# A change to a kernel

A Trainium2 kernel in Tile. Each change is traced through the code before it is run; then its result is given, and at the end why.

## The inputs

From the reference program:

~~~python
D_MODEL = 1024
BATCH = 1
SEQ = 1024
DEPTH = 2
CTX_LEN = 256
GRID_W = 64
Q_BLOCK = 128
ROPE_BASE = 10000.0
EPS = 1e-6
GQA_HEADS = 8
GQA_KV_HEADS = 2
GQA_HEAD_DIM = 64
MLA_HEADS = 8
MLA_Q_RANK = 256
MLA_KV_RANK = 128
MLA_NOPE_DIM = 64
MLA_ROPE_DIM = 32
MLA_V_DIM = 64
ATTN_WIDTH = GQA_HEADS * GQA_HEAD_DIM + MLA_HEADS * MLA_V_DIM
ATTN_SPLITS = (GQA_HEADS * GQA_HEAD_DIM, GQA_KV_HEADS * GQA_HEAD_DIM, GQA_KV_HEADS * GQA_HEAD_DIM,
               MLA_Q_RANK, MLA_KV_RANK, MLA_ROPE_DIM, ATTN_WIDTH)
ATTN_IN = (GQA_HEADS + 2 * GQA_KV_HEADS) * GQA_HEAD_DIM + MLA_Q_RANK + MLA_KV_RANK + MLA_ROPE_DIM + ATTN_WIDTH
HY_WIDTH = D_MODEL
HY_ORDER = 2
HY_SHORT = 3
HY_BANDS = 16
HY_EMB = 1 + 2 * HY_BANDS
HY_FFN = 64
HY_FAST_DECAY = 0.3
HY_SLOW_DECAY = 1.5
HY_DECAY_TARGET = 1e-2
kernel_name = "hybrid_gqa_mla_hyena_prefix_dit"
~~~

The reference program's inputs, by name, type and shape:

~~~text
x: float32 [1, 1024, 1024]
c: float32 [1, 1024]
ctx: float32 [1, 256, 1024]
c_ctx: float32 [1024]
ada_w: float32 [2, 1024, 3072]
ada_b: float32 [2, 3072]
norm_w: float32 [2, 1024]
attn_w_in: float32 [1, 1024, 2208]
attn_q_norm: float32 [1, 64]
attn_k_norm: float32 [1, 64]
mla_q_norm: float32 [1, 256]
mla_kv_norm: float32 [1, 128]
mla_w_uq: float32 [1, 256, 768]
mla_w_ukv: float32 [1, 128, 1024]
attn_w_out: float32 [1, 1024, 1024]
hy_w_in: float32 [1, 1024, 4096]
hy_conv_w: float32 [1, 3, 3072]
hy_conv_b: float32 [1, 3072]
hy_ffn_w1: float32 [1, 33, 64]
hy_ffn_b1: float32 [1, 64]
hy_ffn_w2: float32 [1, 64, 64]
hy_ffn_b2: float32 [1, 64]
hy_ffn_w3: float32 [1, 64, 4096]
hy_ffn_b3: float32 [1, 4096]
hy_freq: float32 [1, 64]
hy_skip: float32 [1, 2, 1024]
hy_w_out: float32 [1, 1024, 1024]
final_norm_w: float32 [1024]
~~~

## The kernel

This version passes the check below. Parts that the changes do not touch are left out, as marked.

~~~python
from contextlib import ExitStack
import numpy as np
import concourse.bass as bass
import concourse.tile as tile
from concourse import mybir
F32 = mybir.dt.float32
F32R = mybir.dt.float32r
AF = mybir.ActivationFunctionType
ALU = mybir.AluOpType
AX = mybir.AxisListType
PSUM = bass.MemoryType.PSUM
DRAM = bass.MemoryType.DRAM
P = 128
D = 1024
T = 1024
NT = 8
NC = 2
NK = 8
KEYS = 1280
# ... lines 20 to 22 left out
PI_IN = 3.1415925
C1 = 6.28125
C2 = 0.0019350051879882812
C3 = 3.0198372195022047e-07
MAGIC = 12582912.0
class Ctx:
    pass
class Streams:
    def __init__(self):
        self.now = 0.0
        self.live = []
        self.n = 0
    def add(self, prio, gen, delay=0.0):
        self.live.append([prio, self.n, gen, self.now + delay, None])
        self.n += 1
    def step(self, s):
        try:
            r = next(s[2])
        except StopIteration:
            self.live.remove(s)
            return
        if callable(r):
            s[4] = r
            s[3] = self.now
        else:
            self.now += r[0]
            s[3] = self.now + r[1]
    def run(self):
        while self.live:
            for s in self.live:
                if s[4] is not None and s[4]():
                    s[4] = None
                    s[3] = max(s[3], self.now)
            ok = [s for s in self.live if s[4] is None]
            if not ok:
                raise RuntimeError("streams wait for each other")
            go = [s for s in ok if s[3] <= self.now]
            if go:
                self.step(min(go, key=lambda s: s[:2]))
            else:
                self.now = min(s[3] for s in ok)
def mm3(nc, ps, lh, ll, rh, rl, start, stop):
    nc.tensor.matmul(ps, lh, rh, start=start, stop=False)
    nc.tensor.matmul(ps, lh, rl, start=False, stop=False)
    nc.tensor.matmul(ps, ll, rh, start=False, stop=stop)
def f(ap):
    return ap.bitcast(F32)
def backbone(tc, I, out, dbg=None):
    nc = tc.nc
    es = ExitStack()
    def pool(name, side="left", **k):
        return tc.tile_pool(name=name, bufs=1, side=side, reuse_waits="tile", **k)
    def dump(name, ap):
        if dbg is not None and name in dbg:
            nc.sync.dma_start(dbg[name], ap)
    psum = es.enter_context(tc.tile_pool(name="psum", bufs=1, space=PSUM))
    dram = es.enter_context(tc.tile_pool(name="dram", bufs=1, space=DRAM))
    cp = es.enter_context(pool("const"))
    cnt = [0]
    def nm(s):
        cnt[0] += 1
        return f"{s}_{cnt[0]}"
    def pw():
        return psum.tile([P, 1024], F32, tag="w", bufs=2, name=nm("pw"))
    psel = [0]
    def pq():
        psel[0] = (psel[0] + 1) % 4
        return psum.tile([P, 512], F32, tag="ttcv"[psel[0]], bufs=(2, 2, 1, 1)[psel[0]], name=nm("pq"))
    x1d = dram.tile([NT, P, D], F32, tag="x1d", name="x1d")
    Kd = dram.tile([2, NT, P, 2048], F32, tag="Kd", name="Kd")
    zd = dram.tile([NT, P, T], F32, tag="zd", name="zd")
    gbd = dram.tile([2, D], F32, tag="gbd", name="gbd")
    ident = cp.tile([P, P], F32, tag="ident", name="ident")
    nc.sync.dma_start(ident, I["ident"])
    ones = cp.tile([P, P], F32, tag="ones", name="ones")
    nc.vector.memset(ones, 1.0)
    eps = cp.tile([P, 1], F32, tag="eps", name="eps")
    nc.vector.memset(eps, EPS)
    def colvec(pl, src, n, name):
        t = pl.tile([P, n], F32, tag=name, name=name)
        nc.scalar.dma_start(t, src.rearrange("(k p) -> p k", p=P))
        return t
    def rstd_of(pl, ssq, n, d, name):
        s = pl.tile([P, n], F32, tag="rs_s", bufs=3, name=nm(name))
        nc.scalar.activation(s, ssq, AF.Sqrt, bias=eps, scale=1.0 / d)
# ... lines 108 to 172 stand in the diff
        for k in range(NK):
            ps = pq()
            for i, t in enumerate(xr):
                nc.tensor.transpose(ps[:, i * P:(i + 1) * P], t[:, k * P:(k + 1) * P], ident)
            hv = hi[:, k, t0:t0 + W]
            nc.scalar.activation(hv, ps[:, :W], AF.Identity, bias=S[:, k:k + 1], scale=A[:, k:k + 1])
            raw = pl.tile([P, W], F32, tag="mraw", bufs=2, name=nm("mraw"))
            nc.vector.tensor_scalar(raw, ps[:, :W], A[:, k:k + 1], S[:, k:k + 1], ALU.mult, ALU.add)
            nc.gpsimd.tensor_tensor(lo[:, k, t0:t0 + W], raw, f(hv), ALU.subtract)
    def sum_sq(pl, xt, bufs=3):
        ssq = pl.tile([P, 1], F32, tag="ssq", bufs=4, name=nm("ssq"))
        xr = pl.tile([P, D], F32, tag="xr", bufs=bufs, name=nm("xr"))
        nc.scalar.activation(xr, xt, AF.Square, accum_out=ssq)
        return xr, rstd_of(pl, ssq, 1, D, "rx")
    def normalise(pl, xt, bufs=3):
        xr, r = sum_sq(pl, xt, bufs)
        nc.gpsimd.tensor_scalar(xr, xt, r, 0.0, ALU.mult, ALU.add)
        return xr
    ph = ExitStack()
    hp = ph.enter_context(pool("h", "right"))
    h0h = hp.tile([P, NK, T], F32R, tag="h0h", name="h0h")
    h0l = hp.tile([P, NK, T], F32R, tag="h0l", name="h0l")
    phx = ExitStack()
# ... lines 196 to 351 stand in the diff
    ckl = ckp.tile([P, KEYS], F32R, tag="ckl", name="ckl")
    kpe = ckp.tile([P, KEYS], F32R, tag="kpe", name="kpe")
    gt_es = ExitStack()
    gtp = gt_es.enter_context(pool("gate"))
    gT = gtp.tile([P, NK, T], F32, tag="gT", name="gT")
    pp_es = ExitStack()
    pp = pp_es.enter_context(pool("pout"))
    NKT = NC + NT
    pA = pp.tile([P, NKT, 288], F32, tag="pA", name="pA")
    pB = pp.tile([P, NKT, 128], F32, tag="pB", name="pB")
    pC = pp.tile([P, NT, 256], F32, tag="pC", name="pC")
    pD = pp.tile([P, NT, 512], F32, tag="pD", name="pD")
    win = I["attn_w_in"][0].rearrange("(k p) n -> p k n", p=P)
    chunks = [(288, [(512, 768, 0), (1152, 1184, 256)], [(pA, 0, 0, 288)]),
# ... lines 366 to 373 stand in the diff
        if flip[0]:
            nc.scalar.copy(dst, src)
        else:
            nc.vector.tensor_copy(dst, src)
    def banks4():
        flip[0] ^= 1
        if flip[0]:
            return [pq() for _ in range(4)]
        return [ps[:, c:c + 512] for ps in (pw(), pw()) for c in (0, 512)]
    wp_es = [None, None]
    halves = {}
    def load_half(ci, hf):
        w, cols, _ = chunks[ci]
        if hf == 0 and ci == 0:
            wp_es[0] = ExitStack()
            wp_es[1] = wp_es[0].enter_context(pool("wa"))
        wp = wp_es[1]
        W = 320
        wh = wp.tile([P, 4, W], F32R, tag="wh", bufs=3, name=nm("wh"))
        wl = wp.tile([P, 4, W], F32R, tag="wl", bufs=3, name=nm("wl"))
        for k in range(4):
# ... lines 395 to 397 left out
            nc.scalar.copy(wh[:, k, :w], r[:, :w])
            nc.gpsimd.tensor_tensor(wl[:, k, :w], r[:, :w], f(wh[:, k, :w]), ALU.subtract)
        halves[ci, hf] = (wh, wl)
    def in_chunks():
        load_half(0, 0)
        load_half(0, 1)
        for ci in range(4):
            w, _, outs = chunks[ci]
            tiles = ([("x", t) for t in range(NC)] if ci < 2 else []) + [("l", t) for t in range(NT)]
# ... lines 407 to 409 left out
            for gi, g in enumerate(groups):
# ... lines 411 to 433 left out
    def gates():
        with pool("wg") as wp:
            wt = {}
            def load(i):
                if i < 8:
                    r = wp.tile([P, NK, P], F32, tag="wr", bufs=2, name=nm("wr"))
                    nc.sync.dma_start(r, win[:, :, 1184 + i * P:1184 + (i + 1) * P])
                    wh = wp.tile([P, NK, P], F32R, tag="wh", bufs=2, name=nm("wh"))
                    wl = wp.tile([P, NK, P], F32R, tag="wl", bufs=2, name=nm("wl"))
                    nc.scalar.copy(wh, r)
                    nc.gpsimd.tensor_tensor(wl, r, f(wh), ALU.subtract)
                    wt[i] = wh, wl
# ... lines 446 to 460 left out
    def rope(rp, dst, x, n, h, C_, S_, hq):
# ... lines 462 to 464 left out
        for hf in range(2):
            b_ = 2 * hq * hf
# ... lines 467 to 472 left out
    def sumsq(rp, ss, x, m, d):
        sq = rp.tile([P, 1280], F32, tag="rt1", bufs=1, name=nm("hsq"))[:, :m * d].rearrange("p (m e) -> p m e", e=d)
        nc.scalar.activation(sq.rearrange("p m e -> p (m e)") if len(x.shape) == 2 else sq, x, AF.Square)
        nc.vector.tensor_reduce(ss, sq, AX.X, ALU.add)
    def elementwise():
# ... lines 478 to 486 left out
        for n_ in ("q", "k"):
# ... lines 488 to 503 left out
        sq = rp.tile([P, 1280], F32, tag="rt1", bufs=1, name=nm("hsq")).rearrange("p (t e) -> p t e", e=128)
# ... lines 505 to 507 left out
        sq = rp.tile([P, 1280], F32, tag="rt1", bufs=1, name=nm("hsq")).rearrange("p (t e) -> p t e", e=128)
# ... lines 509 to 519 left out
        nc.vector.tensor_tensor(pB, pB, rk[:, 20:30].unsqueeze(2).to_broadcast([P, NKT, 128]), ALU.mult)
        done.add("ckv")
        yield 0, 1.5
        nc.vector.tensor_tensor(x4[:, 0:2], x4[:, 0:2], wvs["k"][:, 0].unsqueeze(1).unsqueeze(1).to_broadcast([P, 2, 2, 64]), ALU.mult)
        rope(rp, x4[:, 2:], x4[:, 2:], NT, 2, tbk[:, 0], tbk[:, 1], 16)
        yield 0, 5.0
        xp_ = pA[:, 2:, 256:288].unsqueeze(2)
        rope(rp, xp_, xp_, NT, 1, csK[:, 0], csK[:, 1], 8)
        yield 0, 3.0
        done.add("kpe")
        yield lambda: ("chunk", 3) in done
        ss2 = rp.tile([P, 72], F32, tag="ssq2", name="ssq2")
        for tg in range(4):
            sq = rp.tile([P, 1280], F32, tag="rt1", bufs=1, name=nm("hsq"))[:, :1024].rearrange("p (t e) -> p t e", e=512)
            nc.scalar.activation(sq, pD[:, 2 * tg:2 * tg + 2], AF.Square)
            nc.vector.tensor_reduce(ss2[:, 16 * tg:16 * tg + 16], sq.rearrange("p t (h e) -> p (t h) e", e=64), AX.X, ALU.add)
            yield 0, 2.6
        for tg in range(2):
            sq = rp.tile([P, 1280], F32, tag="rt1", bufs=1, name=nm("hsq"))[:, :1024].rearrange("p (t e) -> p t e", e=256)
            nc.scalar.activation(sq, pC[:, 4 * tg:4 * tg + 4], AF.Square)
            nc.vector.tensor_reduce(ss2[:, 64 + 4 * tg:68 + 4 * tg], sq, AX.X, ALU.add)
            yield 0, 2.6
        r2 = rp.tile([P, 72], F32, tag="rq2", name="rq2")
        nc.scalar.activation(r2[:, 0:64], ss2[:, 0:64], AF.Sqrt, bias=eps, scale=1.0 / 64)
        nc.scalar.activation(r2[:, 64:72], ss2[:, 64:72], AF.Sqrt, bias=eps, scale=1.0 / 256)
        nc.vector.reciprocal(r2, r2)
        yield 0, 0.5
        for tg in range(4):
            x4 = pD[:, 2 * tg:2 * tg + 2].rearrange("p t (h e) -> p t h e", e=64)
            r4 = r2[:, 16 * tg:16 * tg + 16].rearrange("p (t h) -> p t h", h=8)
            nc.vector.tensor_tensor(x4, x4, r4.unsqueeze(3).to_broadcast([P, 2, 8, 64]), ALU.mult)
            yield 0, 1.5
            rope(rp, x4, x4, 2, 8, cs[:, 0, 2 * tg:2 * tg + 2], cs[:, 1, 2 * tg:2 * tg + 2], 16)
            yield 0, 4.5
        for tg in range(2):
            nc.vector.tensor_tensor(pC[:, 4 * tg:4 * tg + 4], pC[:, 4 * tg:4 * tg + 4],
                                    r2[:, 64 + 4 * tg:68 + 4 * tg].unsqueeze(2).to_broadcast([P, 4, 256]), ALU.mult)
            yield 0, 1.5
        done.add("rope")
    KB3 = ((0, 4), (4, 8), (8, 10))
    def latents():
        yield lambda: "ckv" in done
        yield 0, 2.0
        for t0, t1 in KB3:
            c = slice(t0 * P, t1 * P)
            W = (t1 - t0) * P
            ps = pq()
            for i in range(t0, t1):
                nc.tensor.transpose(ps[:, (i - t0) * P:(i - t0 + 1) * P], pB[:, i], ident)
            nc.scalar.copy(ckh[:, c], ps[:, :W])
            nc.vector.tensor_tensor(ckl[:, c], ps[:, :W], f(ckh[:, c]), ALU.subtract)
            yield 0.43, 2.0
        yield lambda: "kpe" in done
        yield 0, 4.0
        for t0, t1 in KB3:
            c = slice(t0 * P, t1 * P)
            W = (t1 - t0) * P
            ps = pq()
            for i in range(t0, t1):
                nc.tensor.transpose(ps[0:32, (i - t0) * P:(i - t0 + 1) * P], pA[:, i, 256:288], ident)
            nc.scalar.copy(kpe[0:32, c], ps[0:32, :W])
            nc.vector.tensor_tensor(kpe[32:64, c], ps[0:32, :W], f(kpe[0:32, c]), ALU.subtract)
            yield 0.43, 2.0
    S.add(10, in_chunks(), 0)
    S.add(1, elementwise(), 0)
    S.add(2, latents(), 0)
    with tc.manual_schedule(engines=ENG):
        S.run()
    rp_es.close()
    ph.close()
    dump("gT", gT)
    at_es = ExitStack()
    qp = at_es.enter_context(pool("qp", "right"))
# ... lines 593 to 596 left out
    kv_es = ExitStack()
    kvp = kv_es.enter_context(pool("kv", "right"))
# ... lines 599 to 606 left out
    QA, QB = {}, {}
    def stacks():
# ... lines 609 to 611 left out
        for t0, t1 in KB3:
            c = slice(t0 * P, t1 * P)
            W = (t1 - t0) * P
# ... lines 615 to 617 left out
            for v in range(2):
                b_ = slice(64 * v, 64 * v + 64)
# ... lines 620 to 641 left out
    with tc.manual_schedule(engines=ENG):
# ... lines 643 to 646 left out
    def p3():
        s3[0] = (s3[0] + 1) % 3
        return psum.tile([P, 512], F32, tag="ttc"[s3[0]], bufs=(2, 2, 1)[s3[0]], name=nm("p3"))
# ... lines 650 to 657 left out
    def attention():
# ... lines 659 to 662 left out
        def keys_of(kind, h):
# ... lines 664 to 666 left out
            ka, kb, kc = box["K", h]
            return ka, QA[h], lambda gi, cs: [(ka, QA[h][:, cs]), (kb, QB[h][:, cs]), (kc, QA[h][:, cs])]
        mxs = {}
        def max_piece(gi, p):
            kind, h, q = groups[gi]
            K, Q, _ = keys_of(kind, h)
# ... lines 673 to 675 left out
            c0, w = ((0, 512), (512, 512), (1024, 256))[j]
# ... lines 677 to 680 left out
        def max_rows(gi):
# ... lines 682 to 687 left out
            if kind == 0:
                b_ = 64 * (h % 2)
# ... lines 690 to 696 left out
        accs, pvs = {}, {}
        def pv(gi, s, PT, j):
# ... lines 699 to 704 left out
        def add(gi, s, PT, prev):
            if s == 1:
                accs[gi] = ap_.tile([P, 2, 512], F32, tag="acc", bufs=1, name=nm("acc"))
                nc.gpsimd.tensor_tensor(accs[gi], prev, PT, ALU.add)
            elif s in (2, 3):
                nc.gpsimd.tensor_tensor(accs[gi], accs[gi], PT, ALU.add)
            elif s == 4:
                nc.vector.tensor_tensor(accs[gi], accs[gi], PT, ALU.add)
                a = accs[gi]
                accs[gi] = ap_.tile([P, 512], F32, tag="acs", bufs=1, name=nm("acs"))
                nc.vector.tensor_tensor(accs[gi], a[:, 0], a[:, 1], ALU.add)
        Rs = {}
        def sums(gi):
# ... lines 718 to 724 left out
            b_ = slice(64 * (h % 2), 64 * (h % 2) + 64)
# ... lines 726 to 734 left out
        def scale_out(gi):
            kind, h, q = groups[gi]
            b_ = slice(64 * (h % 2), 64 * (h % 2) + 64)
# ... lines 738 to 744 left out
        for gi, (kind, h, q) in enumerate(groups):
# ... lines 746 to 749 left out
            passes = keys_of(kind, h)[2](gi, slice(512 * q, 512 * q + 512))
            prev = None
            for s in range(5):
# ... lines 753 to 773 left out
                PT = ap_.tile([P, 2, 512], F32, tag="PT", bufs=5, name=nm("PT"))
# ... lines 775 to 780 left out
                prev = PT
# ... lines 782 to 809 left out
    def key_stack(h):
        ka, kb, kc = box["K", h]
        src = I["w_ukv"]
# ... lines 813 to 822 left out
        for c0, w in ((0, 512), (512, 512), (1024, 256)):
# ... lines 824 to 831 left out
    def mla_prep():
# ... lines 833 to 860 left out
        def nope(pr):
# ... lines 862 to 865 left out
            for hf in range(2):
                ps = mm_uq(wh, wl, hf)
                c = slice(hf * 512, hf * 512 + 512)
                for i in range(2):
                    b_ = slice(64 * i, 64 * i + 64)
                    A, B = QA[2 * pr + i], QB[2 * pr + i]
# ... lines 872 to 898 left out
        def pe_out(j, hs):
            for hf in range(2):
                c = slice(hf * 512, hf * 512 + 512)
                ph_, pl2 = box["pe", j, hf]
                for h in hs:
                    s_ = slice(32 * h, 32 * h + 32)
                    A, B = QA[4 * j + h], QB[4 * j + h]
# ... lines 906 to 987 left out
    with tc.manual_schedule(engines=ENG):
# ... lines 989 to 997 left out
    with pool("outp") as op:
# ... lines 999 to 1009 left out
        def tail(t, ps):
            xt = ckp.tile([P, KEYS], F32, tag="ckh", bufs=1, name=nm("xt"))[:, :D]
            x1 = ckp.tile([P, KEYS], F32, tag="ckl", bufs=1, name=nm("x1"))[:, :D]
            nc.sync.dma_start(xt, xsrc[t])
            nc.vector.tensor_tensor(x1, ps, gb0, ALU.mult)
            nc.gpsimd.tensor_tensor(x1, x1, xt, ALU.add)
            nc.sync.dma_start(x1d[t], x1)
            if t > 1:
                yield lambda: ("tr", t // 2 - 1) in done
            xrs[t] = normalise(op, x1, 2)
            if t % 2 == 0:
                return
            yield 0, 6.5
            xr = [xrs.pop(t - 1), xrs.pop(t)]
            t0 = (t - 1) * P
            A, Sh = ada["l", 1, "scale"], ada["l", 1, "shift"]
            for k in range(NK):
                ps = pq()
                for i in range(2):
                    nc.tensor.transpose(ps[:, i * P:(i + 1) * P], xr[i][:, k * P:(k + 1) * P], ident)
                hv = h1h[:, k, t0:t0 + 256]
                nc.scalar.activation(hv, ps[:, :256], AF.Identity, bias=Sh[:, k:k + 1], scale=A[:, k:k + 1])
                raw = op.tile([P, 256], F32, tag="mraw", bufs=2, name=nm("mraw"))
                nc.vector.tensor_scalar(raw, ps[:, :256], A[:, k:k + 1], Sh[:, k:k + 1], ALU.mult, ALU.add)
                nc.gpsimd.tensor_tensor(h1l[:, k, t0:t0 + 256], raw, f(hv), ALU.subtract)
                yield 0.22, 0
            done.add(("tr", t // 2))
# ... lines 1037 to 1050 left out
        with tc.manual_schedule(engines=ENG):
# ... lines 1052 to 1056 left out
    done = set()
# ... lines 1058 to 1063 left out
    for t, n_ in ((FA, "FA"), (FB, "FB"), (GB, "GB"), (IA, "IA")):
# ... lines 1065 to 1084 left out
    S = Streams()
# ... lines 1086 to 1126 left out
        nc.scalar.activation(u, ps, AF.Identity, bias=cw[:, 3, ct:ct + 1], scale=cw[:, 1, ct:ct + 1])
# ... lines 1128 to 1145 left out
    def conv(z, o, b):
        yield take("aT")
        free["aT"] -= 1
        aT = yp.tile([P, 16, P], F32, tag="caT", bufs=1, name=nm("caT"))
# ... lines 1150 to 1158 left out
        Kv = Kd[o, b].rearrange("(k p) (u c) -> p k u c", k=2, c=P)
        aus, Ks, A1s = {}, {}, {}
        def load(uc):
            us = slice(4 * uc, 4 * uc + 4)
            au = yp.tile([P, 4, P], F32, tag="cau", bufs=2, name=nm("cau"))
            for i in range(4):
                u = 4 * uc + i
                nc.sync.dma_start(au[:, i, :], aT[8 * u:8 * u + 8, :, :])
            K = yp.tile([P, 2, 4, P], F32, tag="K", bufs=2, name=nm("K"))
            for h in range(2):
                nc.sync.dma_start(K[64 * h:64 * h + 64], Kv[:, :, us, :])
            if uc == 0:
                nc.sync.dma_start(K[64:65, 0, 0, :], Kd[o, b, 64:65, 0:P])
                nc.gpsimd.memset(K[0:1, 1, 0, :], 0.0)
                nc.gpsimd.memset(K[64:65, 1, 0, :], 0.0)
            aus[uc], Ks[uc] = au, K
# ... lines 1175 to 1190 left out
        for uc in range(5):
# ... lines 1192 to 1256 left out
    with tc.manual_schedule(engines=ENG):
# ... lines 1258 to 1271 left out
        gb1 = op.tile([P, D], F32, tag="gb", name="gb1")
        nc.sync.dma_start(gb1, gbd[1].partition_broadcast(P))
        fw = op.tile([P, D], F32, tag="fw", name="fw")
# ... lines 1275 to 1284 left out
            xt = op.tile([P, D], F32, tag="xt", bufs=2, name=nm("xt"))
# ... lines 1286 to 1304 left out
def constants():
    W = lambda num, den: np.exp(-2j * np.pi * (np.asarray(num) % den) / den)
# ... lines 1307 to 1320 left out
    FK = np.zeros((P, P))
# ... lines 1322 to 1327 left out
    B = np.zeros((16, 64, 2, 2, 64))
# ... lines 1329 to 1348 left out
    FBk = np.zeros((P, 16, P))
# ... lines 1350 to 1374 left out
    emb = np.concatenate([t[:, None].astype(np.float64), np.cos(ang), -np.sin(ang)], axis=1)
    tneg = np.where(n == 1024, -1e30, -t[tok].astype(np.float64)).T
    e = emb[tok]
    emb2 = np.stack([e[:, :64].reshape(1024, 33), e[:, 64:].reshape(1024, 33)]).transpose(2, 0, 1)
    lo, hi = np.log(1e-2) / 1.5, np.log(1e-2) / 0.3
    absd = np.abs(np.linspace(lo, hi, 1024))
    ind = np.zeros((34, P))
# ... lines 1382 to 1428 left out
~~~

## The check

Each version is built for the chip and then run in the instruction-level simulator with its race detector on. The run must end, and the outputs must be finite and agree with the reference within bounds. A version can fail by a data race, a semaphore race, a deadlock, NaN or inf, wrong values, a read of memory that it has not written, or a refusal by the build. The simulator fills memory that was never written with NaN and refuses most reads of bytes that still belong to an earlier tile. Tile gives a tile its slot at its first write; tiles of one tag take their slots in the order in which the code first writes them, while other ready work may be reordered; a deadlock over slots is found when the kernel is built.

## Change 1, to the kernel above

~~~diff
--- before.py
+++ after.py
@@ -108,65 +108,59 @@
         r = pl.tile([P, n], F32, tag="rs_r", bufs=4, name=nm(name))
         nc.vector.reciprocal(r, s)
         return r
-    sl = cp.tile([P, NK], F32, tag="sl", name="sl")
-    sx = cp.tile([P, NK], F32, tag="sx", name="sx")
-    craw = cp.tile([P, 2, NK], F32, tag="craw", name="craw")
-    nc.scalar.dma_start(craw[:, 0, :], I["c"].rearrange("b (p k) -> p (b k)", k=NK))
-    nc.scalar.dma_start(craw[:, 1, :], I["c_ctx"].rearrange("(p k) -> p k", k=NK))
-    nc.scalar.activation(sl, craw[:, 0, :], AF.Silu)
-    nc.scalar.activation(sx, craw[:, 1, :], AF.Silu)
     nwT = [colvec(cp, I["norm_w"][i], NK, f"nwT{i}") for i in range(2)]
-    def ada_vec(pl, acc, layer, part, name):
-        ps = pq()
-        for i in range(NK):
-            nc.tensor.matmul(ps[:, 2 * i:2 * i + 2], acc[:, i * P:(i + 1) * P], ones[:, 0:2], start=True, stop=True)
-        b = pl.tile([P, NK], F32, tag="adab", bufs=2, name=nm("adab"))
-        nc.scalar.dma_start(b, I["ada_b"][layer, part * D:(part + 1) * D].rearrange("(k p) -> p k", p=P))
-        v = cp.tile([P, NK], F32, tag=name, name=name)
-        nc.vector.tensor_tensor(v, ps[:, 0:16].rearrange("p (k two) -> p k two", two=2)[:, :, 0], b, ALU.add)
-        return v
-    def ada_scale(v, layer, name):
-        a = cp.tile([P, NK], F32, tag=name, name=name)
-        nc.vector.scalar_tensor_tensor(a, v, 1.0, nwT[layer], ALU.add, ALU.mult)
-        return a
-    def ada_gate(pl, acc, layer):
-        b = pl.tile([1, D], F32, tag="adaw", bufs=3, name=nm("gateb"))
-        nc.scalar.dma_start(b, I["ada_b"][layer:layer + 1, 2 * D:3 * D])
-        g = pl.tile([1, D], F32, tag="adaw", bufs=3, name=nm("gateg"))
-        for h in range(2):
-            ps = pq()
-            nc.tensor.matmul(ps, ones, acc[:, h * 512:(h + 1) * 512], start=True, stop=True)
-            nc.vector.tensor_tensor(g[:, h * 512:(h + 1) * 512], ps[0:1, :], b[:, h * 512:(h + 1) * 512], ALU.add)
-        nc.sync.dma_start(gbd[layer:layer + 1, :], g)
     ada = {}
-    def ada_layer(pl, layer, with_ctx, eng):
+    done = set()
+    S = Streams()
+    def ada_layer(pl, layer, who):
         w = I["ada_w"][layer].rearrange("(p k) n -> p k n", k=NK)
-        for part in range(3):
-            accs = [pl.tile([P, D], F32, tag="acc_l", bufs=2, name=nm("accl"))]
-            svs = [sl]
-            if with_ctx and part < 2:
-                accs.append(pl.tile([P, D], F32, tag="acc_x", bufs=1, name=nm("accx")))
-                svs.append(sx)
-            for k in range(NK):
-                wt = pl.tile([P, D], F32, tag="adaw", bufs=3, name=nm("adaw"))
-                nc.sync.dma_start(wt, w[:, k, part * D:(part + 1) * D])
-                for acc, s in zip(accs, svs):
-                    if k == 0:
-                        eng.tensor_scalar(acc, wt, s[:, 0:1], 0.0, ALU.mult, ALU.add)
-                    elif eng is nc.vector:
-                        nc.vector.scalar_tensor_tensor(acc, wt, s[:, k:k + 1], acc, ALU.mult, ALU.add)
-                    else:
-                        tmp = pl.tile([P, D], F32, tag="acc_x", bufs=1, name=nm("adat"))
-                        eng.tensor_scalar(tmp, wt, s[:, k:k + 1], 0.0, ALU.mult, ALU.add)
-                        eng.tensor_tensor(acc, acc, tmp, ALU.add)
-            for who, acc in zip(("l", "x"), accs):
-                if part == 0:
-                    ada[who, layer, "shift"] = ada_vec(pl, acc, layer, 0, f"sh{who}{layer}")
-                elif part == 1:
-                    v = ada_vec(pl, acc, layer, 1, f"sv{who}{layer}")
-                    ada[who, layer, "scale"] = ada_scale(v, layer, f"sc{who}{layer}")
-                else:
-                    ada_gate(pl, acc, layer)
+        bT = pl.tile([P, 2, NK], F32, tag="adab", bufs=1, name=nm("adab"))
+        for i in range(2):
+            nc.sync.dma_start(bT[:, i], I["ada_b"][layer, i * D:(i + 1) * D].rearrange("(k p) -> p k", p=P))
+        ps = psum.tile([P, 512], F32, tag="c", bufs=1, name=nm("pada"))
+        for k in range(NK):
+            wt = pl.tile([P, 2 * D], F32, tag="adaw", bufs=2, name=nm("adaw"))
+            nc.sync.dma_start(wt, w[:, k, 0:2 * D])
+            yield 0, 1.0
+            for i in range(4):
+                nc.tensor.matmul(ps[32 * i:32 * i + 32, :], sT[:, k, :], wt[:, 512 * i:512 * i + 512],
+                                 start=k == 0, stop=k == NK - 1)
+            yield 1.0, 2.5
+        row = pl.tile([P, 512], F32, tag="adar", bufs=1, name=nm("adar"))
+        nc.vector.tensor_copy(row, ps)
+        yield 0, 0.8
+        ps = psum.tile([P, 512], F32, tag="c", bufs=1, name=nm("pada"))
+        for j in range(4):
+            nc.tensor.transpose(ps[:, j * P:(j + 1) * P], row[:, j * P:(j + 1) * P], ident)
+        pv = ps.rearrange("p (j i r) -> p i j r", i=4, r=32)
+        yield 0.43, 0.3
+        for r, n_ in enumerate(who):
+            sh = cp.tile([P, NK], F32, tag=f"sh{n_}{layer}", name=f"sh{n_}{layer}")
+            nc.vector.tensor_tensor(sh.rearrange("p (i j) -> p i j", j=4), pv[:, 0:2, :, r],
+                                    bT[:, 0].rearrange("p (i j) -> p i j", j=4), ALU.add)
+            sc = cp.tile([P, NK], F32, tag=f"sc{n_}{layer}", name=f"sc{n_}{layer}")
+            nc.vector.tensor_tensor(sc.rearrange("p (i j) -> p i j", j=4), pv[:, 2:4, :, r],
+                                    bT[:, 1].rearrange("p (i j) -> p i j", j=4), ALU.add)
+            nc.vector.scalar_tensor_tensor(sc, sc, 1.0, nwT[layer], ALU.add, ALU.mult)
+            ada[n_, layer, "shift"], ada[n_, layer, "scale"] = sh, sc
+        done.add(("ada", layer))
+        gb = pl.tile([P, 512], F32, tag="adag", bufs=1, name=nm("adag"))
+        for i in range(2):
+            nc.sync.dma_start(gb[32 * i:32 * i + 1], I["ada_b"][layer:layer + 1, (4 + i) * 512:(5 + i) * 512])
+        ps = psum.tile([P, 512], F32, tag="c", bufs=1, name=nm("pada"))
+        for k2 in range(NK // 2):
+            wt = pl.tile([P, 2 * D], F32, tag="adaw", bufs=2, name=nm("adaw")).rearrange("p (k n) -> p k n", k=2)
+            nc.sync.dma_start(wt, w[:, 2 * k2:2 * k2 + 2, 2 * D:3 * D])
+            yield 0, 1.0
+            for k in range(2):
+                for i in range(2):
+                    nc.tensor.matmul(ps[32 * i:32 * i + 32, :], sT[:, 2 * k2 + k, :], wt[:, k, 512 * i:512 * i + 512],
+                                     start=k2 == 0 and k == 0, stop=k2 == 3 and k == 1)
+            yield 1.8, 2.5
+        for i in range(2):
+            r_ = slice(32 * i, 32 * i + 1)
+            nc.vector.tensor_tensor(gb[r_], ps[r_], gb[r_], ALU.add)
+            nc.sync.dma_start(gbd[layer:layer + 1, 512 * i:512 * i + 512], gb[r_])
     def modulate_T(pl, xr, hi, lo, t0, A, S):
         n = len(xr)
         W = n * P
@@ -196,156 +190,253 @@
     hxp = phx.enter_context(pool("hx", "right"))
     hxh = hxp.tile([P, NK, 256], F32R, tag="hxh", name="hxh")
     hxl = hxp.tile([P, NK, 256], F32R, tag="hxl", name="hxl")
-    with pool("filt", "right") as fp:
-        Hh = fp.tile([P, 16, P], F32R, tag="Hh", name="Hh")
-        Hl = fp.tile([P, 16, P], F32R, tag="Hl", name="Hl")
-        w3h = fp.tile([P, 2, D], F32R, tag="w3h", name="w3h")
-        w3l = fp.tile([P, 2, D], F32R, tag="w3l", name="w3l")
-        b4 = fp.tile([34, 2, D], F32R, tag="b4", name="b4")
-        ind = fp.tile([34, P], F32R, tag="ind", name="ind")
-        FKc = fp.tile([P, P], F32, tag="FK", name="FKc")
-        FBk = fp.tile([P, 16, P], F32, tag="FBk", name="FBk")
-        dlt = fp.tile([P, D], F32, tag="dlt", name="dlt")
-        tng = fp.tile([P, 16], F32, tag="tng", name="tng")
-        with pool("mlp") as mp:
-            emb = mp.tile([33, 2, 1024], F32, tag="emb", name="emb")
-            nc.sync.dma_start(emb, I["emb"])
-            w1 = mp.tile([33, 64], F32, tag="w1", name="w1")
-            nc.sync.dma_start(w1, I["hy_ffn_w1"][0])
-            w2 = mp.tile([P, 64], F32, tag="w2", name="w2")
-            fr = mp.tile([P, 1], F32, tag="fr", name="fr")
-            b1 = mp.tile([P, 1], F32, tag="b1", name="b1")
-            b2 = mp.tile([P, 1], F32, tag="b2", name="b2")
+    ENG = {mybir.EngineType.PE, mybir.EngineType.Activation, mybir.EngineType.DVE, mybir.EngineType.Pool}
+    fp_es = ExitStack()
+    fp = fp_es.enter_context(pool("filt", "right"))
+    craw = fp.tile([P, 2, NK], F32, tag="craw", name="craw")
+    nc.sync.dma_start(craw[:, 0, :], I["c"].rearrange("b (p k) -> p (b k)", k=NK))
+    nc.sync.dma_start(craw[:, 1, :], I["c_ctx"].rearrange("(p k) -> p k", k=NK))
+    sT = fp.tile([P, NK, 32], F32, tag="sT", name="sT")
+    nc.vector.memset(sT, 0.0)
+    for i in range(2):
+        nc.scalar.activation(sT[:, :, i], craw[:, i, :], AF.Silu)
+    Hh = fp.tile([P, 16, P], F32R, tag="Hh", name="Hh")
+    Hl = fp.tile([P, 16, P], F32R, tag="Hl", name="Hl")
+    ind = fp.tile([34, P], F32R, tag="ind", name="ind")
+    FKc = fp.tile([P, P], F32, tag="FK", name="FKc")
+    FBk = fp.tile([P, 16, P], F32, tag="FBk", name="FBk")
+    tng = fp.tile([P, 16], F32, tag="tng", name="tng")
+    CB = 256
+    passes = [(cq, o) for cq in range(4) for o in range(2)]
+    b4s = [fp.tile([34, CB], F32R, tag=f"b4{i}", name=f"b4{i}") for i in range(2)]
+    coef = {}
+    def coefs(p):
+        if p >= len(passes):
+            return
+        cq, o = passes[p]
+        c = slice(cq * CB, cq * CB + CB)
+        w3v = I["hy_ffn_w3"][0].rearrange("k (o d c) -> d k o c", o=2, d=2)
+        w3r = fp.tile([P, CB], F32, tag="w3r", bufs=2, name=nm("w3r"))
+        for h in range(2):
+            nc.sync.dma_start(w3r[64 * h:64 * h + 64, :], w3v[h][:, o, c])
+        b3r = fp.tile([2, CB], F32, tag="b3r", bufs=2, name=nm("b3r"))
+        nc.sync.dma_start(b3r, I["hy_ffn_b3"][0].rearrange("(o d c) -> d o c", o=2, d=2)[:, o, c])
+        dl = fp.tile([P, CB], F32, tag="dlt", bufs=2, name=nm("dlt"))
+        nc.sync.dma_start(dl, I["absd"][c].partition_broadcast(P))
+        skp = fp.tile([1, CB], F32, tag="skp", bufs=2, name=nm("skp"))
+        nc.sync.dma_start(skp, I["hy_skip"][0, o:o + 1, c])
+        coef[p] = [w3r, b3r, dl, skp]
+    def split_coefs(p):
+        w3r, b3r, dl, skp = coef[p]
+        w3h = fp.tile([P, CB], F32R, tag="w3h", bufs=2, name=nm("w3h"))
+        w3l = fp.tile([P, CB], F32R, tag="w3l", bufs=2, name=nm("w3l"))
+        nc.scalar.copy(w3h, w3r)
+        nc.gpsimd.tensor_tensor(w3l, w3r, f(w3h), ALU.subtract)
+        b4 = b4s[p % 2]
+        if p < 2:
+            nc.vector.memset(f(b4), 0.0)
+        nc.scalar.copy(b4[0:2], b3r)
+        nc.vector.tensor_tensor(b4[32:34], b3r, f(b4[0:2]), ALU.subtract)
+        coef[p] = w3h, w3l, b4, dl, skp
+    def mlp():
+        mp_es = ExitStack()
+        mp = mp_es.enter_context(pool("mlp", "right"))
+        emb = mp.tile([33, 2, 1024], F32, tag="emb", name="emb")
+        nc.sync.dma_start(emb, I["emb"])
+        w1 = mp.tile([33, 64], F32, tag="w1", name="w1")
+        nc.sync.dma_start(w1, I["hy_ffn_w1"][0])
+        w2 = mp.tile([P, 64], F32, tag="w2", name="w2")
+        fr = mp.tile([P, 1], F32, tag="fr", name="fr")
+        b1 = mp.tile([P, 1], F32, tag="b1", name="b1")
+        b2 = mp.tile([P, 1], F32, tag="b2", name="b2")
+        for h in range(2):
+            sl_ = slice(64 * h, 64 * h + 64)
+            nc.sync.dma_start(fr[sl_, :], I["hy_freq"].rearrange("a p -> p a"))
+            nc.sync.dma_start(b1[sl_, :], I["hy_ffn_b1"].rearrange("a p -> p a"))
+            nc.sync.dma_start(b2[sl_, :], I["hy_ffn_b2"].rearrange("a p -> p a"))
+            nc.sync.dma_start(w2[sl_, :], I["hy_ffn_w2"][0])
+        coefs(0)
+        nc.sync.dma_start(tng, I["tneg"])
+        indr = mp.tile([34, P], F32, tag="indr", name="indr")
+        nc.sync.dma_start(indr, I["ind"])
+        nc.sync.dma_start(FKc, I["FK"])
+        nc.sync.dma_start(FBk, I["FBk"])
+        Hr = mp.tile([P, 16, P], F32, tag="Hr", name="Hr")
+        nc.gpsimd.memset(Hr, 0.0)
+        yield 0, 2.5
+        def sin_arg(ps, b_):
+            a = mp.tile([P, 512], F32, tag="sa", bufs=2, name=nm("sa"))
+            nc.vector.tensor_scalar(a, ps, b_, fr, ALU.add, ALU.mult)
+            k = mp.tile([P, 512], F32, tag="sk", bufs=2, name=nm("sk"))
+            nc.vector.tensor_scalar(k, a, 1.0 / (2 * np.pi), MAGIC, ALU.mult, ALU.add)
+            nc.vector.tensor_scalar(k, k, MAGIC, 0.0, ALU.subtract, ALU.add)
+            for c in (C1, C2, C3):
+                nc.vector.scalar_tensor_tensor(a, k, -c, a, ALU.mult, ALU.add)
+            nc.vector.tensor_scalar(a, a, PI_IN, -PI_IN, ALU.min, ALU.max)
+            return a
+        h1s, as_ = [], []
+        for q in range(2):
+            ps = pq()
             for h in range(2):
-                sl_ = slice(64 * h, 64 * h + 64)
-                nc.sync.dma_start(fr[sl_, :], I["hy_freq"].rearrange("a p -> p a"))
-                nc.sync.dma_start(b1[sl_, :], I["hy_ffn_b1"].rearrange("a p -> p a"))
-                nc.sync.dma_start(b2[sl_, :], I["hy_ffn_b2"].rearrange("a p -> p a"))
-                nc.sync.dma_start(w2[sl_, :], I["hy_ffn_w2"][0])
-            nc.sync.dma_start(tng, I["tneg"])
-            nc.sync.dma_start(dlt, I["absd"].partition_broadcast(P))
-            nc.sync.dma_start(FKc, I["FK"])
-            w3r = mp.tile([P, 2, D], F32, tag="w3r", name="w3r")
-            w3v = I["hy_ffn_w3"][0].rearrange("k (o d c) -> d k o c", o=2, d=2)
+                nc.tensor.matmul(ps[64 * h:64 * h + 64, :], w1, emb[:, h, q * 512:(q + 1) * 512], start=True, stop=True)
+            as_.append(sin_arg(ps, b1))
+            yield 1.0, 0
+        for q in range(2):
+            h1 = mp.tile([P, 512], F32, tag="h1", bufs=2, name=nm("h1"))
+            nc.scalar.activation(h1, as_[q], AF.Sin)
+            h1s.append(h1)
+        yield 0, 8.0
+        as_ = []
+        for q in range(2):
+            ps = pq()
             for h in range(2):
-                nc.sync.dma_start(w3r[64 * h:64 * h + 64, :, :], w3v[h])
-            b3r = mp.tile([2, 2, D], F32, tag="b3r", name="b3r")
-            nc.sync.dma_start(b3r, I["hy_ffn_b3"][0].rearrange("(o d c) -> d o c", o=2, d=2))
-            nc.gpsimd.dma_start(ind, I["ind"])
-            nc.sync.dma_start(FBk, I["FBk"])
-            def sin_of(ps, b, name):
-                a = mp.tile([P, 512], F32, tag="sa", bufs=2, name=nm("sa"))
-                nc.vector.tensor_scalar(a, ps, b, fr, ALU.add, ALU.mult)
-                k = mp.tile([P, 512], F32, tag="sk", bufs=2, name=nm("sk"))
-                nc.vector.tensor_scalar(k, a, 1.0 / (2 * np.pi), MAGIC, ALU.mult, ALU.add)
-                nc.vector.tensor_scalar(k, k, MAGIC, 0.0, ALU.subtract, ALU.add)
-                for c in (C1, C2, C3):
-                    nc.vector.scalar_tensor_tensor(a, k, -c, a, ALU.mult, ALU.add)
-                nc.vector.tensor_scalar(a, a, PI_IN, -PI_IN, ALU.min, ALU.max)
-                return a
-            nc.scalar.copy(w3h, w3r)
-            nc.gpsimd.tensor_tensor(w3l, w3r, f(w3h), ALU.subtract)
-            nc.vector.memset(f(b4), 0.0)
-            nc.scalar.copy(b4[0:2], b3r)
-            nc.vector.tensor_tensor(b4[32:34], b3r, f(b4[0:2]), ALU.subtract)
-            Hr = mp.tile([P, 16, P], F32, tag="Hr", name="Hr")
-            nc.gpsimd.memset(Hr, 0.0)
-            for q in range(2):
-                ps = pq()
-                for h in range(2):
-                    nc.tensor.matmul(ps[64 * h:64 * h + 64, :], w1, emb[:, h, q * 512:(q + 1) * 512],
-                                     start=True, stop=True)
-                a = sin_of(ps, b1, "h1")
-                h1 = mp.tile([P, 512], F32, tag="h1", bufs=2, name=nm("h1"))
-                nc.scalar.activation(h1, a, AF.Sin)
-                ps = pq()
-                for h in range(2):
-                    s_ = slice(64 * h, 64 * h + 64)
-                    nc.tensor.matmul(ps[s_, :], w2[s_, :], h1[s_, :], start=True, stop=True)
-                a = sin_of(ps, b2, "h2")
-                for h in range(2):
-                    s_ = slice(64 * h, 64 * h + 64)
-                    nc.scalar.activation(Hr[s_, q * 8:q * 8 + 8, s_], a[s_, :].rearrange("p (g m) -> p g m", m=64), AF.Sin)
-                nc.scalar.copy(Hh[:, q * 8:q * 8 + 8], Hr[:, q * 8:q * 8 + 8])
-                nc.gpsimd.tensor_tensor(Hl[:, q * 8:q * 8 + 8], Hr[:, q * 8:q * 8 + 8], f(Hh[:, q * 8:q * 8 + 8]), ALU.subtract)
-            dump("Hr", Hr)
-        fw_es = ExitStack()
-        fw = fw_es.enter_context(pool("filtw", "right"))
-        with pool("ada0") as ap:
-            ada_layer(ap, 0, True, nc.vector)
-        with pool("xprep") as xp:
-            for who, src, nt, hi, lo in (("x", I["ctx"].rearrange("b (g m) d -> g m (b d)", m=P), NC, hxh, hxl),
-                                         ("l", I["x"].rearrange("b (m g) d -> g m (b d)", g=NT), NT, h0h, h0l)):
-                for t in range(0, nt, 2):
-                    xs = []
-                    for i in range(2):
-                        xt = xp.tile([P, D], F32, tag="xt", bufs=2, name=nm("xt"))
-                        nc.scalar.dma_start(xt, src[t + i])
-                        xs.append(normalise(xp, xt))
-                    modulate_T(xp, xs, hi, lo, t * P, ada[who, 0, "scale"], ada[who, 0, "shift"])
-        with pool("ada1") as ap2:
-            ada_layer(ap2, 1, False, nc.gpsimd)
-        dump("h0h", f(h0h))
-        dump("h0l", f(h0l))
-        CB = 256
-        for o in range(2):
-            for cq in range(4):
-                c0 = cq * CB
-                aT = fw.tile([P, 16, CB], F32, tag="aT", bufs=1, name=nm("aT"))
-                acc = fw.tile([P, 512], F32, tag="kacc", bufs=1, name=nm("kacc"))
-                for gp in range(7, -1, -1):
+                s_ = slice(64 * h, 64 * h + 64)
+                nc.tensor.matmul(ps[s_, :], w2[s_, :], h1s[q][s_, :], start=True, stop=True)
+            as_.append(sin_arg(ps, b2))
+            yield 1.0, 0
+        nc.scalar.copy(ind, indr)
+        for q in range(2):
+            a = as_[q]
+            c = slice(8 * q, 8 * q + 8)
+            for h in range(2):
+                s_ = slice(64 * h, 64 * h + 64)
+                nc.scalar.activation(Hr[s_, c, s_], a[s_, :].rearrange("p (g m) -> p g m", m=64), AF.Sin)
+        split_coefs(0)
+        for q in (1, 0):
+            c = slice(8 * q, 8 * q + 8)
+            nc.scalar.copy(Hh[:, c], Hr[:, c])
+            nc.vector.tensor_tensor(Hl[:, c], Hr[:, c], f(Hh[:, c]), ALU.subtract)
+        mp_es.close()
+        fw_box.append(fw_es.enter_context(pool("filtw", "right")))
+        yield 0, 10.0
+        done.add("mlp")
+    fw_es = ExitStack()
+    fw_box = []
+    def gen(fw):
+        for p, (cq, o) in enumerate(passes):
+            coefs(p + 1)
+            w3h, w3l, b4, dl, skp = coef.pop(p)
+            if p > 1:
+                yield lambda: ("B", p - 2) in done
+            aT = fw.tile([P, 16, CB], F32, tag="aT", bufs=2, name=nm("aT"))
+            acc = fw.tile([P, 1024], F32, tag="kacc", bufs=1, name=nm("kacc"))
+            prev = None
+            def first_stage(kn, g0):
+                for j in range(2):
+                    pa = pq()
+                    nc.tensor.matmul(pa, FKc, kn[:, j * 512:(j + 1) * 512], start=True, stop=True)
+                    nc.scalar.copy(aT[:, g0 + 2 * j:g0 + 2 * j + 2, :], pa.rearrange("p (g c) -> p g c", c=CB))
+            for gq in range(3, -1, -1):
+                ps = pw()
+                dec = fw.tile([P, 1024], F32, tag="dec", bufs=1, name=nm("dec"))
+                for i in range(4):
+                    g = 4 * gq + i
+                    nc.scalar.activation(dec[:, i * CB:(i + 1) * CB], dl, AF.Exp, scale=tng[:, g:g + 1])
+                    pv = ps[:, i * CB:(i + 1) * CB]
+                    nc.tensor.matmul(pv, ind, b4, start=True, stop=False)
+                    mm3(nc, pv, Hh[:, g], Hl[:, g], w3h, w3l, False, True)
+                kn = fw.tile([P, 1024], F32, tag="kern", bufs=2, name=nm("kern"))
+                nc.vector.tensor_tensor(kn, ps, dec, ALU.mult)
+                if gq == 3:
+                    nc.scalar.activation(acc, kn, AF.Abs)
+                else:
+                    nc.scalar.activation(dec, kn, AF.Abs)
+                    nc.gpsimd.tensor_tensor(acc, acc, dec, ALU.add)
+                yield 1.71, 0
+                if prev is not None:
+                    first_stage(*prev)
+                    yield 1.71, 0
+                prev = kn, 4 * gq
+            if p + 1 < len(passes):
+                split_coefs(p + 1)
+            yield 0, 3.0
+            pn = pq()
+            for i in range(4):
+                nc.tensor.matmul(pn[:, :CB], ones, acc[:, i * CB:(i + 1) * CB], start=i == 0, stop=i == 3)
+            rn = fw.tile([P, CB], F32, tag="rn", bufs=2, name=nm("rn"))
+            nc.vector.reciprocal(rn, pn[:, :CB])
+            tp = fw.tile([1, CB], F32, tag="tp", bufs=1, name=nm("tp"))
+            nc.vector.tensor_tensor(tp, pn[0:1, :CB], skp, ALU.mult)
+            nc.vector.tensor_tensor(prev[0][0:1, :CB], prev[0][0:1, :CB], tp, ALU.add)
+            yield 1.71, 2.5
+            first_stage(*prev)
+            S.add(2 + p, second(fw, p, aT, rn), 6.0)
+            yield 1.71, 0
+    def second(fw, p, aT, rn):
+        cq, o = passes[p]
+        aus = {}
+        def load(uc):
+            au = fw.tile([P, 4, CB], F32, tag="au", bufs=2, name=nm("au"))
+            for i in range(4):
+                u = 4 * uc + i
+                nc.sync.dma_start(au[:, i, :], aT[8 * u:8 * u + 8, :, :])
+            aus[uc] = au
+        load(0)
+        load(1)
+        yield 0, 5.0
+        for uc in range(4):
+            au = aus.pop(uc)
+            kc = fw.tile([P, 4, CB], F32, tag="kc", bufs=1, name=nm("kc"))
+            for j in range(2):
+                pb = pq()
+                for i in range(2):
+                    nc.tensor.matmul(pb[:, i * CB:(i + 1) * CB], FBk[:, 4 * uc + 2 * j + i, :], au[:, 2 * j + i, :], start=True, stop=True)
+                nc.vector.tensor_tensor(kc[:, 2 * j:2 * j + 2, :], pb.rearrange("p (u c) -> p u c", c=CB),
+                                        rn.unsqueeze(1).to_broadcast([P, 2, CB]), ALU.mult)
+                yield 0.85, 0.3
+            if uc < 2:
+                load(uc + 2)
+            Kv = Kd[o, 2 * cq:2 * cq + 2].rearrange("h p (u c) -> p u h c", c=P)
+            for h in range(2):
+                nc.sync.dma_start(Kv[:, 4 * uc:4 * uc + 4, h, :], kc[:, :, h * P:(h + 1) * P])
+        done.add(("B", p))
+    def xprep(xp):
+        for who, src, nt, hi, lo in (("x", I["ctx"].rearrange("b (g m) d -> g m (b d)", m=P), NC, hxh, hxl),
+                                     ("l", I["x"].rearrange("b (m g) d -> g m (b d)", g=NT), NT, h0h, h0l)):
+            A, Sh = ada[who, 0, "scale"], ada[who, 0, "shift"]
+            for t in range(0, nt, 2):
+                xs = []
+                for i in range(2):
+                    xt = xp.tile([P, D], F32, tag="xt", bufs=3, name=nm("xt"))
+                    nc.sync.dma_start(xt, src[t + i])
+                    xs.append(xt)
+                yield 0, 3.0
+                for xt in xs:
+                    ssq = xp.tile([P, 1], F32, tag="ssq", bufs=2, name=nm("ssq"))
+                    sq = xp.tile([P, D], F32, tag="sq", bufs=1, name=nm("sq"))
+                    nc.scalar.activation(sq, xt, AF.Square, accum_out=ssq)
+                    r = rstd_of(xp, ssq, 1, D, "rx")
+                    nc.vector.tensor_scalar(xt, xt, r, 0.0, ALU.mult, ALU.add)
+                    yield 0, 2.5
+                t0 = t * P
+                for k in range(NK):
                     ps = pq()
                     for i in range(2):
-                        g = 2 * gp + i
-                        mv = slice(c0, c0 + CB)
-                        pv = ps[:, i * CB:(i + 1) * CB]
-                        nc.tensor.matmul(pv, ind, b4[:, o, mv], start=True, stop=False)
-                        mm3(nc, pv, Hh[:, g], Hl[:, g], w3h[:, o, mv], w3l[:, o, mv], False, True)
-                    dec = fw.tile([P, 512], F32, tag="dec", bufs=2, name=nm("dec"))
-                    for i in range(2):
-                        g = 2 * gp + i
-                        nc.scalar.activation(dec[:, i * CB:(i + 1) * CB], dlt[:, c0:c0 + CB], AF.Exp, scale=tng[:, g:g + 1])
-                    kn = fw.tile([P, 512], F32, tag="kern", bufs=3, name=nm("kern"))
-                    nc.vector.tensor_tensor(kn, ps, dec, ALU.mult)
-                    if gp == 7:
-                        nc.scalar.activation(acc, kn, AF.Abs)
-                    else:
-                        nc.scalar.activation(dec, kn, AF.Abs)
-                        nc.vector.tensor_tensor(acc, acc, dec, ALU.add)
-                    if gp == 0:
-                        pn = pq()
-                        nc.tensor.matmul(pn[:, :CB], ones, acc[:, :CB], start=True, stop=False)
-                        nc.tensor.matmul(pn[:, :CB], ones, acc[:, CB:], start=False, stop=True)
-                        rn = fw.tile([P, CB], F32, tag="rn", bufs=1, name=nm("rn"))
-                        nc.vector.reciprocal(rn, pn[:, :CB])
-                        tp = fw.tile([1, CB], F32, tag="tp", bufs=1, name=nm("tp"))
-                        skp = fw.tile([1, CB], F32, tag="skp", bufs=1, name=nm("skp"))
-                        nc.sync.dma_start(skp, I["hy_skip"][0, o:o + 1, c0:c0 + CB])
-                        nc.vector.tensor_tensor(tp, pn[0:1, :CB], skp, ALU.mult)
-                        nc.vector.tensor_tensor(kn[0:1, :CB], kn[0:1, :CB], tp, ALU.add)
-                    pa = pq()
-                    nc.tensor.matmul(pa, FKc, kn, start=True, stop=True)
-                    nc.scalar.copy(aT[:, 2 * gp:2 * gp + 2, :], pa.rearrange("p (g c) -> p g c", c=CB))
-                for uc in range(4):
-                    au = fw.tile([P, 4, CB], F32, tag="au", bufs=2, name=nm("au"))
-                    kc = fw.tile([P, 4, CB], F32, tag="kc", bufs=2, name=nm("kc"))
-                    for i in range(4):
-                        u = 4 * uc + i
-                        nc.sync.dma_start(au[:, i, :], aT[8 * u:8 * u + 8, :, :])
-                    for j in range(2):
-                        pb = pq()
-                        for i in range(2):
-                            u = 4 * uc + 2 * j + i
-                            nc.tensor.matmul(pb[:, i * CB:(i + 1) * CB], FBk[:, u, :], au[:, 2 * j + i, :], start=True, stop=True)
-                        nc.vector.tensor_tensor(kc[:, 2 * j:2 * j + 2, :], pb.rearrange("p (u c) -> p u c", c=CB),
-                                                rn.unsqueeze(1).to_broadcast([P, 2, CB]), ALU.mult)
-                    for h in range(2):
-                        nc.gpsimd.dma_start(Kd[o, 2 * cq + h].rearrange("p (u c) -> p u c", c=P)[:, 4 * uc:4 * uc + 4, :],
-                                            kc[:, :, h * P:(h + 1) * P])
-        fw_es.close()
+                        nc.tensor.transpose(ps[:, i * P:(i + 1) * P], xs[i][:, k * P:(k + 1) * P], ident)
+                    hv = hi[:, k, t0:t0 + 256]
+                    nc.scalar.activation(hv, ps[:, :256], AF.Identity, bias=Sh[:, k:k + 1], scale=A[:, k:k + 1])
+                    raw = xp.tile([P, 256], F32, tag="mraw", bufs=2, name=nm("mraw"))
+                    nc.vector.tensor_scalar(raw, ps[:, :256], A[:, k:k + 1], Sh[:, k:k + 1], ALU.mult, ALU.add)
+                    nc.gpsimd.tensor_tensor(lo[:, k, t0:t0 + 256], raw, f(hv), ALU.subtract)
+                    yield 0.22, 0.5
+    def tokens():
+        with pool("ada0") as ap:
+            yield from ada_layer(ap, 0, ("l", "x"))
+        with pool("xprep") as xp:
+            yield from xprep(xp)
+        with pool("ada1") as ap:
+            yield from ada_layer(ap, 1, ("l",))
+    def filters():
+        yield from mlp()
+        yield from gen(fw_box[0])
+    S.add(0, filters(), 0)
+    S.add(50, tokens(), 0)
+    with tc.manual_schedule(engines=ENG):
+        S.run()
+    fw_es.close()
+    fp_es.close()
     if dbg is not None and "Kd" in dbg:
         nc.sync.dma_start(dbg["Kd"], Kd)
-    ENG = {mybir.EngineType.PE, mybir.EngineType.Activation, mybir.EngineType.DVE, mybir.EngineType.Pool}
     ck_es = ExitStack()
     ckp = ck_es.enter_context(pool("ck"))
     ckh = ckp.tile([P, KEYS], F32R, tag="ckh", name="ckh")
@@ -366,8 +457,6 @@
               (256, [(1024, 1152, 0), (768, 896, 128)], [(pB, 0, 0, 128), (pC, 0, 128, 128)]),
               (320, [(896, 1024, 0), (0, 192, 128)], [(pC, 128, 0, 128), (pD, 0, 128, 192)]),
               (320, [(192, 512, 0)], [(pD, 192, 0, 320)])]
-    done = set()
-    S = Streams()
     flip = [0]
     def evac(dst, src):
         flip[0] ^= 1
~~~

### Trace

1. The hunks in order.
- Hunk 1 removes `sl`, `sx`, `ada_vec`, `ada_scale` and `ada_gate`. It adds early `done` and `S`, and makes `ada_layer` a generator. That generator uses tags `adab`, `adaw`, `adar` and `adag`, and three successive `pada` PSUM tiles of tag `c`, bufs 1.
- Hunk 2 opens `filt` by ExitStack and adds `craw`, `sT` [P,8,32] and per-pass coefficient tiles. It turns the filter work into generators `mlp`, `gen` and `second`, and the token work into `xprep` and `tokens`, all run by `S.run()` under `manual_schedule`. `Kd` is now written from the sync queue.
- Hunk 3 drops the later `done` and `S`.

2. Names. Does anything read `sl`, `sx` or `ada` entries under changed names? The keys written are `("l",0)`, `("x",0)` and `("l",1)`, with "shift" and "scale". The reader `tail` uses `ada["l", 1, "scale"]`, which is written. `ENG` is defined before its new first use. `done` and `S` survive from hunk 1, and `S.live` is empty after the first run. Closed for the printed readers.

3. The arithmetic of `ada_layer`. `sT[:, k, :]` is [128,32] and `wt[:, 512*i:...]` is [128,512], so the product is [32,512] at partitions 32i. The four groups share one 2 KiB bank but lie in four different quadrants. By the Trainium skill's PSUM page, `first_mm` clears only the bank on the quadrants written, so `start=k == 0` four times does not disturb the others. After the transposes, column j*128+32i+r holds element 512i+128j+p, so k = 4i+j. `pv[:, 0:2, :, r]` gives shift and `pv[:, 2:4, :, r]` gives scale. `sT` columns 2 to 31 are zero from the memset. The values are right.

4. The gate. The matmuls write rows 0:32 and 32:64. `gb[r_]` and `ps[r_]` are rows 0 and 32, each in one quadrant, and bias row 32 is loaded by the DMA. `[4+i]*512` spans 2048 to 3072. Every byte read has been written.

5. Space, in bytes per partition, at the peak with `filtw` and `ada1` (or `ada0`) open.
- h is 65536 and hx is 16384.
- filt: 64 + 1024 + 16384 + 512 + 512 + 8192 + 64 + 2048 + 6·2048 = 41088.
- filtw: 32768 + 4096 + 4096 + 8192 + 2048 + 1024 + 8192 + 4096 = 64512.
- ada: 16384 + 2048 + 2048 + 64 = 20544.
- const: about 1312.

The total is 209376 against about 208 KiB. It fits, with about 3.5 KiB left. `mlp` closes before `filtw` opens on the same side, and the token pools are on the left.

6. PSUM slots. Who else uses tag `c`? `pq()` is unchanged: `psel[0] = (psel[0] + 1) % 4` and `tag="ttcv"[psel[0]], bufs=(2, 2, 1, 1)`. Its values 1, 2, 3, 0 give t, c, v, t. So every fourth `pq` takes the single `c` slot. `ada_layer` takes the same slot and keeps it over eight `yield 1.0, 2.5`. Can a `pq` tile of tag `c` be first written between the k=0 and k=7 matmuls?

7. The streams by hand. Before `S.run()` no printed line calls `pq`, so psel = 0.
- now=0: filters (priority 0) run the loads and `yield 0, 2.5`, ready at 2.5. tokens (priority 50) open `ada0`, load wt 0 and `yield 0, 1.0`, ready at 1.0.
- now=1.0: tokens issue four matmuls with k=0 into `pada`, the first write of tag `c`. `yield 1.0, 2.5` makes now=2.0, ready at 4.5. This tile has 28 matmuls and a `tensor_copy` to come.
- now=2.5: filters, `mlp` q=0: `pq()` gives psel 1, tag t. Two matmuls are issued, then `sin_arg`. `yield 1.0, 0` makes now=3.5.
- now=3.5: filters q=1: `pq()` gives psel 2, tag `c`. Two matmuls write it. `yield 1.0, 0` makes now=4.5.
- now=4.5: filters are ready again and have the lower priority number. They issue the two `Sin` activations and `yield 0, 8.0`, ready at 12.5. Then tokens issue k=1 into the old `pada` tile.

8. Consequence on PE. The order is: pada k=0, q=0 (t), q=1 (c), pada k=1, and so on. The q=1 matmul needs the one `c` slot. The slot is released only when all accessors of `pada` have finished, among them matmuls k=1 to 7 and `nc.vector.tensor_copy(row, ps)`. Those matmuls stand behind the q=1 matmul on the same engine. If the build keeps this order on PE, none of them can pass it.

9. Could the scheduler lift pada k=1 over the blocked matmul? The run is inside `tc.manual_schedule(engines=ENG)`, and `ENG` holds PE, so the emission order of the streams is the engine order. Slot order on the tag also agrees with the code: `pada` first, q=1 second. Nothing in `Streams.step` checks that `c` is free; a callable is yielded only for `("B", p - 2)`. The cycle is closed.

10. Does the later code show the same hazard handled? `p3` uses `"ttc"`, so it leaves out tag v. No such variant is used in `mlp`, `gen`, `second` or `xprep`. Even with the first collision gone, the gate's `pada` is held over four trips, and `gen` keeps calling `pq()` in between.

11. Remaining places, briefly.
- `aT` has bufs 2. Pass p waits for `("B", p-2)`, and `second` reads `aT` only in `load`, so slot reuse follows emission order.
- `au` has bufs 2. `load(uc + 2)` comes after the matmuls that read `au` uc. A second instance of `second` may overlap the first one, but p waits only for p-2. Pass p-1's stream has the smaller priority number and most of a pass in which to finish, so it looks orderly.
- `split_coefs(p + 1)` rewrites `b4s[(p+1) % 2]` after pass p-1's matmuls were emitted. It is ordered by the tile dependency.
- `tp` is added to row 0 of the last kernel tile before `first_stage`. This comes after the Abs sum, as before.
- `Hr` is copied before `mp_es.close()`.

12. Weighing. Values, legality and space look sound. The single-slot tag `c` is held by an open accumulation while the other stream's second `pq()` asks for it on the same in-order engine. The times 1.0 and 3.5 are fixed by the stream numbers, so this happens on every build. The forecast is a deadlock over PSUM slots, found when the kernel is built. The only doubt is whether PE order under `manual_schedule` is strict.

Verdict before the run: it deadlocks (chance of passing: 5 in 100).

### Result

The version deadlocked.

~~~text
DeadlockException: Deadlock detected!
Tile pq_11_167 (needed by I-168, InstMatmult from kernel.py::281) is waiting for a slot of tag 'c' of pool 'psum' (bufs=1); all of that tag's slots are held by pada_6_148.
Tile adaw_26_239 (needed by I-240, InstDMACopy from kernel.py::123) is waiting for a slot of tag 'adaw' of pool 'ada0' (bufs=2); all of that tag's slots are held by adaw_16_183, adaw_17_189.
Tile w3r_61_418 (needed by I-419, InstDMACopy from kernel.py::221) is waiting for a slot of tag 'w3r' of pool 'filt' (bufs=2); all of that tag's slots are held by w3r_1_126, w3r_29_253.
Tile b3r_62_421 (needed by I-422, InstDMACopy from kernel.py::223) is waiting for a slot of tag 'b3r' of pool 'filt' (bufs=2); all of that tag's slots are held by b3r_2_129, b3r_30_256.
Tile dlt_63_423 (needed by I-424, InstDMACopy from kernel.py::225) is waiting for a slot of tag 'dlt' of pool 'filt' (bufs=2); all of that tag's slots are held by dlt_31_258, dlt_3_131.
Tile skp_64_425 (needed by I-426, InstDMACopy from kernel.py::227) is waiting for a slot of tag 'skp' of pool 'filt' (bufs=2); all of that tag's slots are held by skp_32_260, skp_4_133.
If the tiles on a line above must be live at the same time, raise bufs= for their tag or give some of them another tag.
  line 1514, in kernel: with tile.TileContext(nc) as tc:
~~~

## Trying a fix

Steps 7 and 8 found it: `pq_11_167` is the `tag="c"` tile of `mlp` q=1, `pada_6_148` the open accumulation, `bufs=1`; the other lines follow. A repair can keep `c` from `pq` during this run. Overlapping `second` streams share `au` and `kc` alike, contrary to step 11.

~~~diff
--- before.py
+++ after.py
@@ -86,7 +86,9 @@
         return psum.tile([P, 1024], F32, tag="w", bufs=2, name=nm("pw"))
     psel = [0]
+    pqt = ["ttv"]
     def pq():
-        psel[0] = (psel[0] + 1) % 4
-        return psum.tile([P, 512], F32, tag="ttcv"[psel[0]], bufs=(2, 2, 1, 1)[psel[0]], name=nm("pq"))
+        psel[0] = (psel[0] + 1) % len(pqt[0])
+        tg_ = pqt[0][psel[0]]
+        return psum.tile([P, 512], F32, tag=tg_, bufs=2 if tg_ == "t" else 1, name=nm("pq"))
     x1d = dram.tile([NT, P, D], F32, tag="x1d", name="x1d")
     Kd = dram.tile([2, NT, P, 2048], F32, tag="Kd", name="Kd")
@@ -364,4 +366,6 @@
             yield 1.71, 0
     def second(fw, p, aT, rn):
+        if p > 0:
+            yield lambda: ("B", p - 1) in done
         cq, o = passes[p]
         aus = {}
@@ -434,4 +438,5 @@
     with tc.manual_schedule(engines=ENG):
         S.run()
+    pqt[0] = "ttcv"
     fw_es.close()
     fp_es.close()
~~~

Only `ada_layer` now takes `c` in the first run, and its three tiles follow one another. Every `pq` tile there has its readers emitted before any yield, so three slots suffice; `banks4` later finds four again. The guard orders the `au` and `kc` users, and pass p still waits only for `("B", p - 2)`, so no cycle of streams arises. No space is added. The risk is an unrelated fault in the large rewrite that the deadlock hid, such as the tight SBUF total. Chance of passing: 72 in 100.

The patched version deadlocked.

~~~text
DeadlockException: Deadlock detected!
Tile xt_1870_9165 (needed by I-9167, InstDMACopy from kernel.py::1107) is waiting for a slot of tag 'ckh' of pool 'ck' (bufs=1); all of that tag's slots are held by ckh_2539.
Tile pq_641_3561 (needed by I-3562, InstMatmult from kernel.py::662) is waiting for a slot of tag 'v' of pool 'psum' (bufs=1); all of that tag's slots are held by pq_637_3533.
If the tiles on a line above must be live at the same time, raise bufs= for their tag or give some of them another tag.
  line 1519, in kernel: with tile.TileContext(nc) as tc:
~~~

### A second try, on top of the first

The run shows the first fault gone; another that it hid now shows, in the second run. `pq_641_3561` is a `latents` tile wanting tag `v`, held by `pq_637_3533`, likely the first of a `banks4` group, which takes four names. The old prefix made 6 + 4 `pq` calls in the ada code, 4 in the MLP, 40 in the token preparation and 200 in the filters: 254, leaving `psel[0]` at 2. The rewrite makes 4 + 40 + 136 = 180 over three tags, leaving 0. The third `latents` call then gets `v` where it got `t`, which has two slots. A group that writes fewer than four banks would leave one `t` free. The repair restores the phase. `S.now` also carries over and may shift float ties, so `S` starts afresh.

~~~diff
--- before.py
+++ after.py
@@ -439,4 +439,6 @@
         S.run()
     pqt[0] = "ttcv"
+    psel[0] = 2
+    S = Streams()
     fw_es.close()
     fp_es.close()
~~~

With `psel[0] = 2`, four tags and a clock at zero, the second run and all later ones emit their instructions and rotate their tags as in the version that passed. The first run is unchanged, and nothing in it remains live when `S` is rebound. No tile or byte is added. What remains is a fault that no run has reached, such as wrong values or a race in the rewritten prefix; hand checks of the layouts found none. Chance of passing: 83 in 100.

The patched version passed the check.

The runs confirm that `c` left the first run's rotation and that the last patch, not run on a chip, clears the second message. It cures both for the check, but the second only through a count. `psel[0] = 2` and `S = Streams()` were not tested apart; the banks per group and the float ties were guesses, the former at left-out lines. The guard in `second` is unproven and gives up overlap. The first try's "contrary to step 11" is not supported: step 11 itself says that a second instance of `second` may overlap the first. `latents` still shares tags with `banks4`.

## Why change 1 failed

The rule is that, while tiles held across a `yield` take all the slots of a tag, no other stream may emit the first write of a tile of that tag on an in-order engine that still has accesses of the held tiles to come. It rests on PE being in `ENG`, and on each slot's release waiting for every accessor. Before the change `ada_vec` took a `pq()` tile, filled it and read it with no other stream between.

The second fault seems to have the same shape, though the lines that use the `banks4` tiles are left out. `banks4` takes four `pq` names at once, and `latents` draws from the same rotation. After four names the rotation is back at the same index, so `latents` can ask for the tag of the group's first tile. Tag `t` has two slots and `v` one, so the phase in which the run starts can decide whether a slot is free. Nothing but the number of earlier `pq` calls had fixed that phase. Any prefix that calls `pq` a different number of times, or over another number of tags, can move it.

On a chip. The build stops while the instructions are being ordered, so no program exists and nothing reaches a chip.

The trace in hindsight. The forecast was right for the first fault, with the right cause; steps 6 to 9 decided it. It did not see the second one: no step counted the `pq` calls of the new prefix against the old.

Step 7 is false at 4.5: "Then tokens issue k=1 into the old `pada` tile". There tokens only load `wt` for k=1 and `yield 0, 1.0`, so the matmuls come at 5.5; PE order is unchanged.

The space sum recounts to 209376 bytes, about 3,400 below the limit of about 212,800. Step 9 took strict emission order from the name `manual_schedule`; the result bears it out. Step 10's later hazard in the gate and `gen` was not run; the patched version removes it with the `"ttv"` rotation. Step 11's "looks orderly" for `au` was not tested without the guard.

To carry over. When straight-line code becomes interleaved generators under a fixed engine order, list every tag of which a stream holds slots across a `yield`, and check that, while all its slots are held, no other stream emits a write to a new tile of that tag ahead of the holder's remaining accesses on the same engine. A rotating allocator can hide such a write. Recount the rotation's phase for later code too: a changed number of calls before it can move a shared tag onto a held slot.
